# A change to a kernel

A Trainium2 kernel in raw Bass. Each change is traced through the code before it is run; then its result is given, and at the end why.

## The inputs

From the reference program:

~~~python
D_MODEL = 1024
BATCH = 1
SEQ = 256
DEPTH = 1
MIX_WIDTH = D_MODEL
SGU_GROUPS = 4
SGU_CH = D_MODEL // 8
SGU_WIDTH = SGU_GROUPS * SGU_CH
CHUNK = 128
DIFF_HEADS = 4
DIFF_QK_DIM = D_MODEL // 16
DIFF_V_DIM = 2 * DIFF_QK_DIM
DIFF_QK_WIDTH = DIFF_HEADS * 2 * DIFF_QK_DIM
DIFF_WIDTH = DIFF_HEADS * DIFF_V_DIM
Q_BLOCK = 128
IN_WIDTH = 2 * SGU_WIDTH + 2 * DIFF_QK_WIDTH + DIFF_WIDTH
MEM_LEN = 256
MEM_HEADS = 4
MEM_HEAD_DIM = D_MODEL // MEM_HEADS
MEM_WIDTH = MEM_HEADS * MEM_HEAD_DIM
N_GROUPS = 4
EXPERTS_PER_GROUP = 8
N_EXPERTS = N_GROUPS * EXPERTS_PER_GROUP
TOP_K = 2
D_EXPERT = D_MODEL // 2
EXPERT_BLOCK = 128
RMS_EPS = 1e-6
LN_EPS = 1e-5
N_MIXERS = 2
ATT_HEADS = 8
ATT_HEAD_DIM = D_MODEL // ATT_HEADS
MOBA_BLOCK = 256
MOBA_TOPK = 3
MOBA_QUERY_CHUNK = 32
MLSTM_HEADS = 8
MLSTM_DV = D_MODEL // MLSTM_HEADS
MLSTM_DQK = MLSTM_DV // 2
MLSTM_CHUNK = 64
GATE_SOFTCAP = 15.0
D_FF = 4 * D_MODEL
N_ATTN_LAYERS = (DEPTH + N_MIXERS - 1) // N_MIXERS
def setup_inputs(seed=0):
    out = dict(first_inputs(seed))
    for name, value in second_inputs(seed + 1).items():
        if name != "x":
            out[name + "_2"] = value
    return out
def setup_inputs(seed=0):
    import zlib
    import numpy as np
    out = dict(_drawn_inputs(seed))
    spreads = {}
    factors = {'sgu_ln_b': 3.914,
     'lambda_k1': 4.558,
     'lambda_q2': 4.616,
     'norm_xq': 2.844,
     'norm_mem': 3.618,
     'b_router_group': 50.016,
     'b_router_expert': 30.916,
     'norm_ffn': 3.055}
    for name, (base, spread) in spreads.items():
        noise = np.random.default_rng([zlib.crc32(name.encode()), seed]).standard_normal(out[name].shape)
        drawn = base * np.exp(spread * noise) if base else spread * noise
        out[name] = __import__('jax').numpy.asarray(drawn.astype(out[name].dtype))
    for name, factor in factors.items():
        out[name] = (out[name] * factor).astype(out[name].dtype)
    return out
~~~

## The kernel

This version passes the check below. Parts that the changes do not touch are left out, as marked.

~~~python
import math
import concourse.bass as bass
from concourse import mybir
F32 = mybir.dt.float32
I32 = mybir.dt.int32
F32R = mybir.dt.float32r
BF16 = mybir.dt.bfloat16
ALU = mybir.AluOpType
ACT = mybir.ActivationFunctionType
AX = mybir.AxisListType.X
P = 128
PIECE = 4096
# ... lines 13 to 15 left out
TILE = 8192
FOUR = 4
# ... lines 18 to 21 left out
class Count:
    def __init__(self, nc, name, order):
        self.sem = nc.alloc_semaphore(name)
        self.value = {}
        self.made = 0
        for key in order:
            self.value[key] = len(self.value) + 1
    def at(self, key):
        return self.sem, self.value[key]
    def inc(self, key):
        self.made += 1
        assert self.value[key] == self.made, key
        return self.sem, 1
# ... lines 35 to 38 left out
    def inc(self):
        self.made += 1
        return self.sem, 1
    def last(self):
        return self.sem, self.made
class Banks:
    def __init__(self, nc, plan, prefix):
        turn, kept, self.bank = list(range(8)), {}, {}
        uses = [[] for _ in range(8)]
        for word in plan.split():
# ... lines 49 to 62 left out
    def freed(self, name):
        return self.free[self.bank[name]].at(name)
    def inc(self, name):
        return self.free[self.bank[name]].sem, 1
# ... lines 67 to 72 left out
    def inc(self, name):
        if name not in self.sems:
            self.sems[name] = self.nc.alloc_semaphore("load_" + name)
        return self.sems[name], 16
# ... lines 77 to 86 left out
    def at(self, name, experts):
        return self.sems[name], experts + self.AHEAD
    def inc(self, name):
        return self.sems[name], 1
# ... lines 91 to 104 left out
mt2@4 mt3@5 mo2@6 mo3@7 fT00@4 fT01@5 logT0@6 fT10@4 fT11@5 logits@6 logT1@7
# ... lines 106 to 109 left out
pT00@4 pT01@5 pT10@6 pT11@7 +v0.0 +v0.1 -v0.0 -v0.1 q0 r1 k0 q1 s0 s1 k1 q2 t0 t1 s2 s3 k2 a0 a1
q3 t2 t3 s4 s5 k3 a2 a3 +v1.0@4 +v1.1@5 t4 t5 s6 s7 +o.0.0@0 +o.0.1@1 +o.1.0@2 +o.1.1@3 -v1.0 -v1.1
a4@6 a5@7 t6@4 t7@5 a6@6 a7@7 -o.0.0 -o.0.1 -o.1.0 -o.1.1
fT00@4 fT01@5 fT10@6 fT11@7 f0 f1 r2 f2 f3 f4 f5 f6 f7 f8 f9 f10 f11 f12 f13 f14@0 f15@7
+y.0.0@0 +y.0.1@1 +y.1.0@2 +y.1.1@3
"""
def build_program(nc, a, out):
    _, S, D = a["x"].shape
    NH = S // P
    KC = D // P
# ... lines 120 to 133 left out
    assert (S, D, M, CHUNK, DE, KC, NH) == (256, 1024, 256, 128, 512, 8, 2)
    HALF = KC // 2
# ... lines 136 to 139 left out
    PE, DVE, SC, POOL, SP = nc.tensor, nc.vector, nc.scalar, nc.gpsimd, nc.sync
    at = -(-nc.sbuf_base // 32) * 32
# ... lines 142 to 157 left out
    gains = nc.alloc_sbuf_tensor("gains", [P, 6, KC], F32)
# ... lines 159 to 179 left out
    lanes2, parts2 = pieces(3, 4, 5, 6), weight_parts("w2", slot_at(0), slot_at(0) + 2 * TILE)
    parts2.append([rounded(f"w2_{part}2", UNIT, slot_at(7) + k * TILE) for k, part in enumerate(("high", "low"))])
    def columns(w, i):
        return w.rearrange("(c p) n -> p c n", p=P)[:, :, 256 * i:256 * (i + 1)]
    def half_rows(w, j, i):
        return w.rearrange("(c p) n -> p c n", p=P)[:, HALF * i:HALF * (i + 1), 512 * j:512 * (j + 1)]
# ... lines 186 to 201 left out
    second = {
        "v0.0": half_rows(w_qkv, 4, 0), "v0.1": half_rows(w_qkv, 4, 1), "q0": columns(w_qkv, 0),
# ... lines 204 to 212 left out
    order1, order2 = list(first), list(second)
    w_first, w_second = a["w_gate_up_first"], a["w_gate_up_second"]
    def buffers(order, alone, three_from=None):
        of, before, held, turn, turns = {}, {}, {}, 0, (0, 1)
        for u in order:
            if u == three_from:
                turn, turns = 2, (0, 1, 3)
            b = 2 if u in alone else turns[turn % len(turns)]
            turn += u not in alone
            of[u], before[u], held[b] = b, alone.get(u, held.get(b)), u
        return of, before
    buffer1, buffer2 = buffers(order1, {"om3": "qm3"}, "km0"), buffers(order2, {"o3": None})
    w_down = a["w_down"]
    loads = Loads(nc)
    lane1_sem = [nc.alloc_semaphore(f"first_lane{i}") for i in range(len(lanes1))]
    lane2_sem = [nc.alloc_semaphore(f"second_lane{i}") for i in range(len(lanes2))]
    slot_sem = [nc.alloc_semaphore(f"expert_slot{i}") for i in range(RING)]
    high1 = Count(nc, "first_high", order1)
    split1 = Count(nc, "first_split", order1)
# ... lines 232 to 240 stand in the diff
    bank1 = Banks(nc, FIRST_BANKS, "first_")
    consts = Count(nc, "constants", ("zero", "ones", "half", "ident", "dist", "alibi", "iota", "tri1", "tri", "rank"))
    squares = Count(nc, "squares", ("h0", "h1", "mem0", "mem1", "xq0", "xq1", "ffn0", "ffn1", "zr0", "zr1", "z0", "z1", "pre0", "pre1"))
    meansq = Count(nc, "mean_square", ("h0", "h1", "mem0", "mem1", "sgu", "o0", "o1", "xq0", "xq1", "ffn0", "ffn1",
                                       "p0", "p1", "a0", "a1", "pre0", "pre1", "y0", "y1"))
    rstd = Count(nc, "rstd", ("h0", "h1", "mem0", "mem1", "sgu", "o0", "o1", "xq0", "xq1", "ffn0", "ffn1", "p0", "z0", "p1",
                              "z1", "a0", "a1", "pre0", "pre1", "y0", "y1"))
    rows_v = Count(nc, "scaled_rows_v", ("mem0", "mem1", "xq0", "xq1"))
    rows_s = Count(nc, "scaled_rows_s", ("mem0", "mem1", "xq0", "xq1", "ffn0", "ffn1", "x0", "x1"))
    turned = Count(nc, "turned", [f"hT{h}{c}" for h in range(2) for c in range(2)] + ["rh"]
                   + [f"memT{h}{c}" for h in range(2) for c in range(2)]
                   + ["sguw", "oT0", "oT1"]
                   + [f"{t}{h}{c}" for t in ("xqT", "fT", "pT") for h in range(2) for c in range(2)] + ["r1"]
                   + [f"eT{h}{c}" for h in range(2) for c in range(2)] + ["r2"])
    norm_wide = Count(nc, "norm_wide", ("h0", "h1", "r10", "r11", "r20", "r21"))
    z_gained = Count(nc, "final_gained", ("columns", 0, 1))
    t_high = Count(nc, "turned_high", [f"hT{h}{c}" for c in range(2) for h in range(2)]
                   + [f"memT{h}{c}" for h in (1, 0) for c in range(2)]
                   + [f"xqT{h}{c}" for h in range(2) for c in range(2)]
                   + [f"pT{h}{c}" for c in range(2) for h in range(2)]
                   + [f"eT{h}{c}" for h in range(2) for c in range(2)])
    heads = [f"d{u}" for u in range(8)] + [f"m{h}" for h in range(MH)] + [f"a{h}" for h in range(H2)]
    scored = Count(nc, "scored", heads)
    negmax = Count(nc, "negmax", heads)
    exped = Count(nc, "exped", [u for u in heads if u[0] != "m"])
    softened = Count(nc, "softened", heads)
    probs_turned = Count(nc, "probs_turned", heads)
    applied = Count(nc, "applied", heads)
    head_high = Count(nc, "head_high", heads[8:])
    vnorm = Count(nc, "v_centred", (0, 1))
    vgain = Count(nc, "v_gained", ("m0", 0, "m1", 1))
    masked = Count(nc, "sgu_masked", ("sguw",))
    u_gelu = Count(nc, "u_gelu", ("u0", "u1"))
    gate_mm = Count(nc, "sgu_multiplied", (0, 1))
    sgu_high = Count(nc, "sgu_high", (0, 1))
    mixed = Count(nc, "mixed_sgu", (0, 1))
    o_copied = Count(nc, "o_copied", (0, 1))
    o_scaled = Count(nc, "o_scaled", (0, 1))
    o_high = Count(nc, "o_high", (0, 1))
    lam_done = Count(nc, "lambda", ("sums", "minus", "neg", "subln"))
    lam_exp = Count(nc, "lambda_exp", ("exp",))
# ... lines 282 to 289 left out
    G_MIX, G_XQ, G_MEM, G_FFN, G_PRE2, G_FFN2 = range(6)
# ... lines 291 to 339 left out
    wr = R[:, 0:KC * NR].rearrange("p (c n) -> p c n", c=KC)
# ... lines 341 to 350 left out
    hot1, hot2, el2 = tile3(784, EPG), tile3(800, EPG), tile3(816, EPG)
    wsel, asel = tile3(832, EPG), tile3(848, EPG)
    logT = R[0:NR, 928:928 + NH * P].rearrange("p (h t) -> p h t", h=NH)
    rows_high_low = [tok(rounded("rows_high", 2048, arena_at + TILE)), tok(rounded("rows_low", 2048, arena_at + 6 * TILE))]
    def half_words(name, at_, n):
        return nc.alloc_sbuf_tensor_at(name, [P, n], BF16, offset=arena_at + 3 * TILE + 4 * at_)[:, :]
    tri16, ones16 = half_words("tri16", 1184, P), half_words("ones16", 1248, P)
    assigned = half_words("assigned", 1312, NH * NE).rearrange("p (h n) -> p h n", h=NH)
    def open_bank(plan, name):
        if before := plan.before(name):
            PE.wait_ge(*before)
        return banks[plan.bank[name]]
    def keep_busy(bank, n):
        for _ in range(n):
            PE.matmul(bank[:, 0:P], ones[:, :], ones[:, :], start=True, stop=True, skip_group_check=True)
    def three(o, lhs, rhs, start, stop):
        (lh, ll), (rh, rl) = lhs, rhs
# ... lines 368 to 374 stand in the diff
        order = [(n, k) for n in range(2) for k in range(KC)]
        if ready:
            order.sort(key=lambda nk: nk[1] // HALF)
        for n, k in order[pairs]:
# ... lines 379 to 384 stand in the diff
            last.then_inc(*unit.inc(u))
    def rows(u, plan, split, unit, early, parts, buffer, x, into, first_row, n_rows, closing, ready=None,
             halves=(0, 1), row_ready=None, closed=None):
        if not row_ready:
            PE.wait_ge(*split.at(u))
        w = [t[:, :].rearrange("p (c n) -> p c n", c=n_rows) for t in parts[buffer[0][u]]]
        for h in halves:
            if ready:
                PE.wait_ge(*ready[h])
            for j, name in enumerate(into[h]):
                for c in range(n_rows):
                    f = first_row + c
                    if row_ready and h == halves[0]:
                        PE.wait_ge(*row_ready[c])
                    last = three(banks[plan.bank[name]][:, :], [t[:, f, h * P:(h + 1) * P] for t in x],
                                 [t[:, c, 512 * j:512 * (j + 1)] for t in w], f == 0, closing and c == n_rows - 1)
                if closed and closing and j == 0:
                    last.then_inc(*closed.inc(name))
            last.then_inc(*(early.inc(u) if h == 0 else unit.inc(u)))
    def turn(plan, tag, ready, count_tag=None, src=XN, halves=(0, 1)):
        s = src.rearrange("t h (c p) -> t h c p", p=P)
        for h in halves:
            for r in ready[h]:
                PE.wait_ge(*r)
            for c4 in range(2):
                bank = open_bank(plan, f"{tag}{h}{c4}")
                for c in range(4):
                    last = PE.transpose(bank[:, c * P:(c + 1) * P], s[:, h, 4 * c4 + c, :], ident[:, :])
                last.then_inc(*turned.inc(f"{count_tag or tag}{h}{c4}"))
    def round_high(u, order, lanes, lane_sem, parts, buffer, high, unit):
        n = order.index(u)
        SC.wait_ge(lane_sem[n % len(lanes)], 16 * (n // len(lanes) + 1))
        if buffer[1][u]:
            SC.wait_ge(*unit.at(buffer[1][u]))
        SC.activation(parts[buffer[0][u]][0][:, :], lanes[n % len(lanes)], ACT.Copy).then_inc(*high.inc(u))
    def evacuate(plan, name, dst, scale=1.0, func=None):
        SC.activation(dst, banks[plan.bank[name]][:, :], func or ACT.Copy, scale=scale).then_inc(*plan.inc(name))
    def evacuate_part(plan, name, dst):
        SC.activation(dst, banks[plan.bank[name]][:, 0:dst.shape[1]], ACT.Copy).then_inc(*plan.inc(name))
    def turned_highs(plan, tag, h, dst, gain, count_tag=None, groups=(0, 1)):
        for c4 in groups:
            name = f"{count_tag or tag}{h}{c4}"
            SC.wait_ge(*turned.at(name))
            for c in range(4):
                k = 4 * c4 + c
                last = SC.activation(dst[:, k, h * P:(h + 1) * P],
                                     banks[plan.bank[f"{tag}{h}{c4}"]][:, c * P:(c + 1) * P], ACT.Copy,
                                     scale=gains[:, gain, k:k + 1])
            last.then_inc(*t_high.inc(name))
    def square_sum(src, dump, name, s):
        SC.activation(dump, src, ACT.Square, scale=ROOT_D, accum_out=s).then_inc(*squares.inc(name))
    def scale_half(tag, h, dst, src):
        SC.wait_ge(*rstd.at(f"{tag}{h}"))
        SC.activation(dst[:, h, 512:1024], src[:, h, 512:1024], ACT.Copy, scale=stat(tag, h)).then_inc(*rows_s.inc(f"{tag}{h}"))
    def take_low(u, order, lanes, parts, buffer, high, split):
        n = order.index(u)
# ... lines 441 to 456 stand in the diff
        DVE.wait_ge(*squares.at(name))
        DVE.tensor_scalar(r, r, RMS_EPS, None, ALU.add).then_inc(*meansq.inc(name))
        DVE.wait_ge(*rstd.at(name))
        DVE.tensor_scalar(dst[:, h, 0:512], src[:, h, 0:512], r, None, ALU.mult).then_inc(*rows_v.inc(name))
    def rsqrt(name, s):
        POOL.wait_ge(*meansq.at(name))
        POOL.tensor_tensor(s, s, minus_half[:, 0:s.shape[1]], ALU.pow).then_inc(*rstd.inc(name))
    def load_first(u):
        n = order1.index(u)
        if n >= len(lanes1):
            SP.wait_ge(*split1.at(order1[n - len(lanes1)]))
        c = first[u].shape[1]
        SP.dma_start(lanes1[n % len(lanes1)].rearrange("p (c n) -> p c n", c=c),
                     first[u]).then_inc(lane1_sem[n % len(lanes1)], 16)
    def load_row(name, src):
        SP.dma_start(bc[:, :], src.partition_broadcast(P).rearrange("q l n -> q (l n)")).then_inc(*loads.inc(name))
    def first_sync():
# ... lines 474 to 481 left out
        for half, name in enumerate(("sgu_ln_g", "sgu_ln_b")):
            SP.dma_start(bc[:, 512 * half:512 * (half + 1)],
# ... lines 484 to 490 left out
        for i in (G_MEM, G_XQ, G_FFN, G_PRE2, G_FFN2):
# ... lines 492 to 510 left out
    def first_gpsimd():
        POOL.memset(ident[:, :], 0.0).then_inc(*consts.inc("zero"))
        POOL.memset(ones[:, :], 1.0).then_inc(*consts.inc("ones"))
        POOL.memset(minus_half, -0.5).then_inc(*consts.inc("half"))
# ... lines 515 to 552 left out
    def first_tensor():
        def f(u, x, ready=(), pairs=slice(0, 2 * KC)):
            features(u, bank1, split1, unit1, parts1, buffer1, x, ready, pairs)
        def r(u, x, into, first_row, n_rows, closing, ready=None, halves=(0, 1)):
            rows(u, bank1, split1, unit1, early1, parts1, buffer1, x, into, first_row, n_rows, closing, ready, halves)
        def out_rows(tag, x, unit, ready=None, halves=(0, 1)):
            into = [[f"{tag}.{h}.{j}" for j in range(2)] for h in range(NH)]
            if unit == 0:
# ... lines 561 to 563 left out
            r(f"{tag}{unit}", x, into, 2 * unit, 2, unit == 3, ready, halves)
# ... lines 565 to 567 left out
        def diff_scores(u):
# ... lines 569 to 573 left out
            for i, name in enumerate((f"s{u}a", f"s{u}b")):
                rows_ = slice(i * DQK, (i + 1) * DQK)
# ... lines 576 to 621 left out
        def logits_turned(h):
            PE.wait_ge(*bank1.freed(f"fT{h}0"))
            PE.wait_ge(*bank1.freed(f"fT{h}1"))
            bank = open_bank(bank1, f"logT{h}")
            for k in range(KC):
                last = PE.matmul(bank[0:NR, 0:P], wr[:, k, :], XT[:, k, h * P:(h + 1) * P], start=k == 0,
                                 stop=k == KC - 1)
# ... lines 629 to 642 left out
        def mem_apply(h):
            pT = scratch(h).rearrange("p (k q) -> p k q", q=S)
# ... lines 645 to 649 left out
            for c in range(2):
                for kb in range(M // P):
                    o = h * MHD + c * P
                    last = PE.matmul(bank[:, c * S:(c + 1) * S], vm[:, kb, o:o + P], pT[:, kb, :],
# ... lines 654 to 658 left out
        for half in range(2):
            u = f"v.{half}"
            rows(u, bank1, split1, unit1, early1, parts1, buffer1, hT, [["v.0"], ["v.1"]], 4 * half, 4, half == 1,
                 [bank1.freed(f"hT{h}{half}") for h in range(NH)],
                 row_ready=[row_split.at(f"{u}{c}") for c in range(3)] + [split1.at(u)])
        f("u0", hT)
        bank = open_bank(bank1, "rh")
# ... lines 666 to 673 left out
        bank = open_bank(bank1, "sguw")
# ... lines 675 to 679 left out
        r("val.0", hT, [["val.0"], ["val.1"]], 0, 4, False, halves=(0,))
        diff_scores(0)
        r("val.0", hT, [["val.0"], ["val.1"]], 0, 4, False, halves=(1,))
# ... lines 683 to 695 left out
        f("km0", memT, pairs=slice(0, KC))
# ... lines 697 to 699 left out
        f("km0", memT, pairs=slice(KC, 2 * KC))
# ... lines 701 to 716 left out
        f("km3", memT, pairs=slice(0, 11))
        o_turn(0)
        f("km3", memT, pairs=slice(11, 2 * KC))
        PE.wait_ge(*bank1.freed("oT0"))
        out_rows("out", mixedT, 2, halves=(0,))
        o_turn(1)
        out_rows("out", mixedT, 3, halves=(0,))
        PE.wait_ge(*bank1.freed("oT1"))
        out_rows("out", mixedT, 2, halves=(1,))
        out_rows("out", mixedT, 3, halves=(1,))
        open_pair("vm0")
        for half in range(2):
            r(f"vm0.{half}", memT, [["vm0.0"], ["vm0.1"]], 4 * half, 4, half == 1)
# ... lines 730 to 755 left out
        out_rows("om", omT, 2, halves=(0,))
        PE.wait_ge(*bank1.freed("mo3"))
        out_rows("om", omT, 3, halves=(0,))
        out_rows("om", omT, 2, halves=(1,))
        x2 = [(bank1.freed(f"om.{h}.0"), bank1.freed(f"om.{h}.1")) for h in range(NH)]
        turn(bank1, "fT", x2, src=X, halves=(0,))
        out_rows("om", omT, 3, halves=(1,))
        PE.wait_ge(*loads.after("router", 3))
        logits_turned(0)
        turn(bank1, "fT", x2, src=X, halves=(1,))
# ... lines 766 to 776 left out
        bank = open_bank(bank1, "ranks")
# ... lines 778 to 784 left out
    def first_scalar():
# ... lines 786 to 790 left out
        def rows_high(u):
            n = order1.index(u)
            SC.wait_ge(lane1_sem[n], 16)
            for c in range(4):
                o = slice(512 * c, 512 * (c + 1))
                done = row_high.inc(f"{u}{c}") if c < 3 else high1.inc(u)
                SC.activation(parts1[buffer1[0][u]][0][:, o], lanes1[n][:, o], ACT.Copy).then_inc(*done)
        def feature_out(u, dst, scale=1.0, func=None):
            SC.wait_ge(*unit1.at(u))
            evacuate(bank1, u, dst, scale, func)
# ... lines 801 to 839 left out
        turned_highs(bank1, "hT", 0, hT[0], G_MIX, groups=(0,))
        turned_highs(bank1, "hT", 1, hT[0], G_MIX, groups=(0,))
        rows_high("v.0")
        turned_highs(bank1, "hT", 0, hT[0], G_MIX, groups=(1,))
        turned_highs(bank1, "hT", 1, hT[0], G_MIX, groups=(1,))
# ... lines 845 to 866 left out
        turned_highs(bank1, "memT", 1, memT[0], G_MEM)
        turned_highs(bank1, "memT", 0, memT[0], G_MEM)
# ... lines 869 to 928 left out
        turned_highs(bank1, "xqT", 0, xqT[0], G_XQ)
        turned_highs(bank1, "xqT", 1, xqT[0], G_XQ)
# ... lines 931 to 959 left out
        SC.dma_start(wr, a["w_router"].rearrange("p (c n) -> p c n", c=KC)).then_inc(*loads.inc("router"))
# ... lines 961 to 964 left out
        def token_chunks(h):
            SC.wait_ge(*turned.at(f"fT{h}1"))
            for c in range(4):
                k = 4 + c
                last = SC.activation(XT[:, k, h * P:(h + 1) * P], banks[bank1.bank[f"fT{h}1"]][:, c * P:(c + 1) * P],
                                     ACT.Copy, scale=gains[:, G_FFN, k:k + 1])
            last.then_inc(*bank1.inc(f"fT{h}1"))
# ... lines 972 to 992 left out
    def first_vector():
        def low(u):
            take_low(u, order1, lanes1, parts1, buffer1, high1, split1)
        def features_out(u, dst, scale):
            DVE.wait_ge(*unit1.at(u))
            DVE.wait_ge(*bank1.freed("rh"))
            DVE.scalar_tensor_tensor(out=dst, in0=banks[bank1.bank[u]][:, :].rearrange("p (n t) -> p n t", t=S),
                                     scalar=scale, in1=row_h.rearrange("p (n t) -> p n t", n=1).to_broadcast([P, 2, S]),
                                     op0=ALU.mult, op1=ALU.mult).then_inc(*bank1.inc(u))
        def rows_lows(u):
            n, p = order1.index(u), parts1[buffer1[0][u]]
            for c in range(4):
                o = slice(512 * c, 512 * (c + 1))
# ... lines 1006 to 1067 left out
        def mem_low(h):
            DVE.wait_ge(*head_high.at(f"m{h}"))
            c = slice(2 * h, 2 * h + 2)
# ... lines 1071 to 1078 left out
        def token_chunks(h):
            DVE.wait_ge(*turned.at(f"fT{h}0"))
            DVE.tensor_tensor(XT[:, 0:4, h * P:(h + 1) * P],
                              banks[bank1.bank[f"fT{h}0"]][:, :].rearrange("p (c t) -> p c t", c=4),
                              gains[:, G_FFN, 0:4].unsqueeze(2).to_broadcast([P, 4, P]),
                              ALU.mult).then_inc(*bank1.inc(f"fT{h}0"))
# ... lines 1085 to 1096 left out
        turned_lows(bank1, "hT", 0, hT, G_MIX, groups=(0,))
        rows_lows("v.0")
        turned_lows(bank1, "hT", 1, hT, G_MIX, groups=(0,))
        for h in range(NH):
            turned_lows(bank1, "hT", h, hT, G_MIX, groups=(1,))
# ... lines 1102 to 1128 left out
        turned_lows(bank1, "memT", 1, memT, G_MEM)
# ... lines 1130 to 1144 left out
        turned_lows(bank1, "memT", 0, memT, G_MEM)
# ... lines 1146 to 1162 left out
        for n in range(NH):
            DVE.wait_ge(*sgu_high.at(n))
            o = slice(n * P, (n + 1) * P)
# ... lines 1166 to 1191 left out
        for qb in range(NH):
# ... lines 1193 to 1196 left out
            o = slice(qb * P, (qb + 1) * P)
# ... lines 1198 to 1209 left out
        turned_lows(bank1, "xqT", 0, xqT, G_XQ)
        turned_lows(bank1, "xqT", 1, xqT, G_XQ)
# ... lines 1212 to 1243 left out
    def over_groups(dst, sel, h):
        return DVE.tensor_tensor(dst.rearrange("p (g e) -> p g e", g=NG),
# ... lines 1246 to 1297 left out
        DVE.scalar_tensor_tensor(out=el2, in0=hot1, scalar=-3.0e38, in1=el, op0=ALU.mult, op1=ALU.add).then_inc(*own_v.inc())
# ... lines 1299 to 1316 left out
        DVE.scalar_tensor_tensor(out=place, in0=ranks[:, 0:2 * NE].rearrange("p (h n) -> p h n", h=NH), scalar=1.0,
                                 in1=assigned, op0=ALU.add, op1=ALU.mult).then_inc(*own_v.inc())
# ... lines 1319 to 1349 left out
    XTE = [arena[i][:, 0:KC * FOUR * SLOTS].rearrange("p (c s) -> p c s", c=KC) for i in (2, 0)]
# ... lines 1351 to 1363 left out
    NPIECES = KC // 2
    K4 = DE // P
    def gather(q, four, p, bank, width=FOUR * SLOTS):
# ... lines 1367 to 1388 left out
    def gate_up(q, n, place, buffer, e, half, chunks_=range(KC // 2)):
        xs = XTE[buffer][:, :, e * SLOTS:(e + 1) * SLOTS]
        wgu = piece(place).rearrange("p (c m n) -> p m c n", c=KC // 2, m=2)
        for c in chunks_:
            k = half * KC // 2 + c
            for t in range(JT):
                last = PE.matmul(GU[t * SLOTS:(t + 1) * SLOTS, 0:NGU], xs[:, k, :],
                                 wgu[:, :, c, t * (DE // JT):(t + 1) * (DE // JT)], start=k == 0, stop=k == KC - 1,
                                 tile_position=(0, t * SLOTS), skip_group_check=True)
        if KC // 2 - 1 in chunks_:
            last.then_inc(*q.inc("gate_up" if half else "gate_up_first"))
# ... lines 1400 to 1432 left out
    def xT_even_out(q, four, p, buffer, gate_up_read, width=FOUR * SLOTS):
        SC.wait_ge(*q.at("piece", NPIECES * four + p + 1))
        SC.wait_ge(*q.at("gate_up", gate_up_read))
        for c in range(2):
            k = 2 * p + c
            last = SC.activation(XTE[buffer][:, k, 0:width], GATH[:, c * width:(c + 1) * width], ACT.Copy,
# ... lines 1439 to 1448 left out
    def y_high_out(q, n, b, odd, turned_, scattered, halves_done=None):
# ... lines 1450 to 1452 left out
        for i in range(JT):
            p, t = slice(i * SLOTS, (i + 1) * SLOTS), i ^ odd
# ... lines 1455 to 1483 left out
    def xT_odd_out(q, four, p, buffer, bank, gate_up_read, width=FOUR * SLOTS):
# ... lines 1485 to 1487 left out
        DVE.tensor_tensor(XTE[buffer][:, 2 * p:2 * p + 2, 0:width],
# ... lines 1489 to 1501 left out
    def y_low_out(q, n, b, odd, halves_done=None, first_low=None):
        for i in range(JT):
# ... lines 1504 to 1507 left out
            p, t = slice(i * SLOTS, (i + 1) * SLOTS), i ^ odd
# ... lines 1509 to 1536 left out
    def tensor_step(n):
        s, four, buffer, pair, odd = n % FOUR, n // FOUR, n // FOUR % 2, n // 2, n % 2
# ... lines 1539 to 1549 left out
        if n == 1:
            gate_up(q, n, first, buffer, s, 0, (0, 1)).then_inc(quarters, 1)
            gate_up(q, n, first, buffer, s, 0, (2, 3))
        else:
            gate_up(q, n, first, buffer, s, 0)
        PE.wait_ge(place_sem[second], value_second)
        if n == 1:
            gate_up(q, n, second, buffer, s, 1, (0, 1)).then_inc(quarters, 1)
            gate_up(q, n, second, buffer, s, 1, (2, 3))
        else:
            gate_up(q, n, second, buffer, s, 1)
# ... lines 1561 to 1598 left out
    def load_half(place, src, half):
        words = slice(half * PIECE // 2, (half + 1) * PIECE // 2)
# ... lines 1601 to 1698 left out
    round_high("v0.0", order2, lanes2, lane2_sem, parts2, buffer2, high2, unit2)
    y_high_out(q, NE - 1, LAST % 3, 1, NE, LAST, last_rows_high)
    round_high("v0.1", order2, lanes2, lane2_sem, parts2, buffer2, high2, unit2)
# ... lines 1702 to 1704 left out
    take_low("v0.0", order2, lanes2, parts2, buffer2, high2, split2)
    def load_second(u):
        n = order2.index(u)
        if n >= len(lanes2):
            SP.wait_ge(*split2.at(order2[n - len(lanes2)]))
# ... lines 1710 to 1713 left out
    for u in order2[0:2]:
        load_second(u)
    SP.wait_ge(*q.at("gate_up_first", NE - 2))
    for u in order2[2:4]:
# ... lines 1718 to 1721 left out
    for u in order2[4:6]:
        load_second(u)
    for u in order2[6:8]:
        load_second(u)
    engines = (PE, DVE, SC, POOL, SP)
    for engine in engines:
# ... lines 1728 to 1780 left out
        for engine in engines:
# ... lines 1782 to 1796 left out
        for engine in engines:
# ... lines 1798 to 1805 left out
    bank2 = Banks(nc, SECOND_BANKS, "second_")
    xT2 = [chunks(rounded("xT_high", 2048, arena_at + 2 * TILE)), chunks(rounded("xT_low", 2048, slot_at(2)))]
# ... lines 1808 to 1818 left out
    def second_sync():
        load_second(order2[8])
        SP.wait_ge(*z_gained.at(1))
        load_row("mix_post", a["norm_mix_post_2"])
        for u in order2[9:25]:
# ... lines 1824 to 1826 left out
        for u in order2[25:]:
            load_second(u)
        for h in range(NH):
            for j in range(2):
                o = slice(512 * j, 512 * (j + 1))
                SP.wait_ge(*added.at(f"y{h}{j}"))
                SP.dma_start(out[0, h * P:(h + 1) * P, o], X[:, h, o]).then_inc(stored, 16)
        SP.wait_ge(stored, 16 * NH * 2)
    def second_gpsimd():
        for h in range(NH):
            rsqrt(f"p{h}", small[:, 20 + h:21 + h])
            r1 = small[:, 16 + 2 * h:17 + 2 * h]
            POOL.tensor_tensor(r1, r1, minus_half[:, 0:1], ALU.pow).then_inc(*rstd.inc(f"z{h}"))
        rsqrt("a0", small[:, 16:17])
        rsqrt("a1", small[:, 18:19])
        rsqrt("pre0", stat("pre", 0))
        rsqrt("pre1", stat("pre", 1))
# ... lines 1844 to 1854 stand in the diff
                for h in halves:
                    for j in range(2):
                        open_bank(bank2, f"{tag}.{h}.{j}")
            r(f"{tag}{unit}", x, into, 2 * unit, 2, unit == of - 1, halves=halves, closed=closed2)
        def own_scores(h):
            if h % 2 == 0:
                PE.wait_ge(*bank2.freed(f"q{h // 2}"))
                PE.wait_ge(*bank2.freed(f"k{h // 2}"))
            bank = open_bank(bank2, f"s{h}")
            for qb in range(NH):
                nk = (qb + 1) * P
                last = PE.matmul(bank[:, qb * S:qb * S + nk], q2T[:, h, qb * P:(qb + 1) * P], k2T[:, h, 0:nk],
                                 start=True, stop=True)
            last.then_inc(*scored.inc(f"a{h}"))
        def own_turn(h):
            sc = scratch(h)
            PE.wait_ge(*softened.at(f"a{h}"))
# ... lines 1872 to 1875 left out
        def own_apply(h):
            pT = scratch(h)
# ... lines 1878 to 1882 left out
            hd = slice(h * DH2, (h + 1) * DH2)
            PE.matmul(bank[:, 0:S], v2[:, 0, hd], pT[:, 0:S], start=True, stop=False)
            PE.matmul(bank[:, P:S], v2[:, 1, hd], pT[:, S:S + P], start=False, stop=True).then_inc(*applied.inc(f"a{h}"))
        def open_pair(tag):
            for h in range(NH):
                open_bank(bank2, f"{tag}.{h}")
        def turn_sum(tag, h, src, ready, count_tag):
            for c4 in range(2):
                PE.wait_ge(*ready[c4])
                bank = open_bank(bank2, f"{tag}{h}{c4}")
                for c in range(4):
                    o = (4 * c4 + c) * P
                    last = PE.transpose(bank[:, c * P:(c + 1) * P], src[:, h, o:o + P], ident[:, :])
                last.then_inc(*turned.inc(f"{count_tag}{h}{c4}"))
        def turn_norms(r):
            bank = open_bank(bank2, r)
            for h in range(NH):
                PE.wait_ge(*norm_wide.at(f"{r}{h}"))
                last = PE.transpose(bank[:, h * P:(h + 1) * P], wide[r][:, h * P:(h + 1) * P], ident[:, :])
            last.then_inc(*turned.inc(r))
# ... lines 1903 to 1911 stand in the diff
        f("q1", xT2)
        own_scores(0)
        own_scores(1)
        f("k1", xT2)
        f("q2", xT2)
        own_turn(0)
        own_turn(1)
        own_scores(2)
        own_scores(3)
        f("k2", xT2)
        own_apply(0)
        own_apply(1)
        f("q3", xT2)
        own_turn(2)
        own_turn(3)
        own_scores(4)
        own_scores(5)
        f("k3", xT2)
# ... lines 1930 to 1932 left out
        r("v1.0", xT2, [["v1.0"], ["v1.1"]], 0, 4, False)
# ... lines 1934 to 1937 left out
        r("v1.1", xT2, [["v1.0"], ["v1.1"]], 4, 4, True)
        PE.wait_ge(*bank2.freed("a1"))
        out_rows("o", o_parts, 0, 4)
        own_apply(4)
        own_apply(5)
        own_turn(6)
        own_turn(7)
        PE.wait_ge(*bank2.freed("a3"))
        out_rows("o", o_parts, 1, 4)
        own_apply(6)
        own_apply(7)
        PE.wait_ge(*bank2.freed("a4"))
        PE.wait_ge(*bank2.freed("a5"))
        out_rows("o", o_parts, 2, 4, (0,))
        PE.wait_ge(*bank2.freed("a6"))
        PE.wait_ge(*bank2.freed("a7"))
        out_rows("o", o_parts, 3, 4, (0,))
        out_rows("o", o_parts, 2, 4, (1,))
        out_rows("o", o_parts, 3, 4, (1,))
# ... lines 1957 to 1963 stand in the diff
            PE.wait_ge(*sq_low.at(i))
            out_rows("y", hid, i, NF)
    def second_scalar():
        def high(u):
            round_high(u, order2, lanes2, lane2_sem, parts2, buffer2, high2, unit2)
        def part_square(tag, h, j, name):
            SC.activation(tok(arena[4 if tag == "a" else 2])[:, h, 512 * j:512 * (j + 1)], banks[bank2.bank[name]][:, :], ACT.Square,
                          scale=ROOT_D, accum_out=small[:, 16 + 2 * h + j:17 + 2 * h + j]).then_inc(*part_sq.inc(f"{tag}{h}{j}"))
        def part_squares(tag, h, names):
            for j in range(2):
                part_square(tag, h, j, names[j])
        def z_copy(b):
            evacuate(bank2, f"z{b}", XN[:, b // 2, 512 * (b % 2):512 * (b % 2 + 1)])
        def z_squares(name, h, src, dump, s):
            square_sum(src[:, h, :], tok(dump)[:, h, :], f"{name}{h}", s)
        def norm_row(r):
            SC.wait_ge(*turned.at(r))
# ... lines 1981 to 1992 left out
            SC.activation(scratch(h)[:, 0:3 * P], banks[bank2.bank[f"t{h}"]][:, 0:3 * P], ACT.Copy).then_inc(*bank2.inc(f"t{h}"))
        def own_out(h):
            SC.wait_ge(*applied.at(f"a{h}"))
            SC.activation(o_parts[0][:, h, :], banks[bank2.bank[f"a{h}"]][:, 0:S], ACT.Copy).then_inc(*head_high.inc(f"a{h}"))
        def squared_high(i):
            kept, square = scratch(2 * (i % 2)), scratch(2 * (i % 2) + 1)
            SC.wait_ge(*bank2.freed(f"f{i}"))
            if i >= 2:
                SC.wait_ge(*sq_low.at(i - 2))
            SC.activation(square, kept, ACT.Square)
            SC.activation(hidden_parts[0][:, 512 * i:512 * (i + 1)], kept, ACT.Square).then_inc(*sq_high.inc(i))
        SC.wait_ge(tokens0_scattered, 1)
        z_copy(0)
        z_copy(1)
        SC.wait_ge(*q.at("scattered", NE // 2))
        z_copy(3)
        SC.wait_ge(*z_gained.at("columns"))
        for c4 in range(2):
            for h in range(NH):
                turned_highs(bank2, "pT", h, xT2[0], G_PRE2, groups=(c4,))
        for h in range(NH):
            SC.wait_ge(*bank2.freed(f"z{2 * h}"))
            SC.wait_ge(*bank2.freed(f"z{2 * h + 1}"))
            z_squares("zr", h, XN, arena[3], small[:, 16 + 2 * h:17 + 2 * h])
        high("q0")
        SC.wait_ge(*z_gained.at(0))
        z_squares("z", 0, X, arena[4], small[:, 20:21])
        SC.wait_ge(*z_gained.at(1))
        z_squares("z", 1, X, arena[4], small[:, 21:22])
        high("k0")
        for h in range(NH):
            SC.wait_ge(*rstd.at(f"z{h}"))
            SC.wait_ge(*squares.at(f"z{h}"))
            SC.activation(X[:, h, :], X[:, h, :], ACT.Copy, scale=small[:, 16 + 2 * h:17 + 2 * h]).then_inc(*rows_s.inc(f"x{h}"))
        norm_row("r1")
        high("q1")
        high("k1")
        high("q2")
        own_exp(0)
# ... lines 2032 to 2050 left out
        own_turn_out(4)
        own_turn_out(5)
        own_exp(6)
        own_exp(7)
        high("o1")
        high("o2")
        own_turn_out(6)
        own_turn_out(7)
        own_out(4)
        own_out(5)
        high("o3")
        own_out(6)
        own_out(7)
        high("f0")
        for h, whole in ((0, early2), (1, unit2)):
            SC.wait_ge(*closed2.at(f"o.{h}.0"))
            part_square("a", h, 0, f"o.{h}.0")
            SC.wait_ge(*whole.at("o3"))
            part_square("a", h, 1, f"o.{h}.1")
        turned_highs(bank2, "fT", 0, xT2[0], G_FFN2, "eT")
        turned_highs(bank2, "fT", 1, xT2[0], G_FFN2, "eT")
        high("f1")
        for h in range(NH):
            SC.wait_ge(*added.at(f"a{h}1"))
            square_sum(X[:, h, :], XN[:, h, :], f"pre{h}", stat("pre", h))
        high("f2")
        norm_row("r2")
        for i in range(NF):
            if i + 3 < NF:
                high(f"f{i + 3}")
            else:
                high(f"y{i + 3 - NF}")
            squared_high(i)
        for i in range(3, NF):
            high(f"y{i}")
        for h, whole in ((0, early2), (1, unit2)):
            SC.wait_ge(*closed2.at(f"y.{h}.0"))
            part_square("y", h, 0, f"y.{h}.0")
            SC.wait_ge(*whole.at(f"y{NF - 1}"))
            part_square("y", h, 1, f"y.{h}.1")
    def second_vector():
        def low(u):
            take_low(u, order2, lanes2, parts2, buffer2, high2, split2)
        def gained(tag, into, h, names):
            s = small[:, 16 + 2 * h:18 + 2 * h]
            for j in range(2):
                o = slice(512 * j, 512 * (j + 1))
# ... lines 2098 to 2101 left out
                DVE.tensor_tensor(into[:, h, o], banks[bank2.bank[names[j]]][:, :], bc[:, o],
# ... lines 2103 to 2112 left out
        def features_out(u, dst, scale):
            DVE.wait_ge(*unit2.at(u))
            DVE.wait_ge(*bank2.freed("r1"))
            DVE.scalar_tensor_tensor(out=dst, in0=banks[bank2.bank[u]][:, :].rearrange("p (n t) -> p n t", t=S),
# ... lines 2117 to 2158 left out
        def add_post(tag, h, of):
            DVE.wait_ge(*rstd.at(f"{tag}{h}"))
            for j in range(2):
                o = slice(512 * j, 512 * (j + 1))
# ... lines 2163 to 2165 left out
        def value_out(j, h):
            DVE.wait_ge(*(early2 if h == 0 else unit2).at(f"v{j}.1"))
# ... lines 2168 to 2170 left out
        def norm_kept(i):
            if i >= 2:
                DVE.wait_ge(*sq_high.at(i - 2))
            DVE.wait_ge(*unit2.at(f"f{i}"))
            DVE.scalar_tensor_tensor(
                out=scratch(2 * (i % 2)).rearrange("p (n t) -> p n t", t=S),
                in0=banks[bank2.bank[f"f{i}"]][:, :].rearrange("p (n t) -> p n t", t=S), scalar=0.0,
                in1=row["r2"].rearrange("p (n t) -> p n t", n=1).to_broadcast([P, 2, S]), op0=ALU.max,
                op1=ALU.mult).then_inc(*bank2.inc(f"f{i}"))
        def squared_low(i):
            DVE.wait_ge(*sq_high.at(i))
            o = slice(512 * i, 512 * (i + 1))
            DVE.tensor_tensor(hidden_parts[1][:, o], scratch(2 * (i % 2) + 1), hidden_parts[0][:, o].bitcast(F32),
                              ALU.subtract).then_inc(*sq_low.inc(i))
        DVE.wait_ge(*loads.after("gain_final", 1))
        DVE.wait_ge(*loads.after("gains", 4))
        DVE.tensor_tensor(gains[:, G_PRE2, :], gains[:, G_PRE2, :], gains[:, G_FINAL, :],
                          ALU.mult).then_inc(*z_gained.inc("columns"))
        DVE.wait_ge(*q.at("scattered", NE // 2))
        DVE.tensor_scalar(XN[:, 1, 0:512], banks[2][:, :], 1.0, None, ALU.mult).then_inc(*bank2.inc("z2"))
# ... lines 2191 to 2197 stand in the diff
        z_gain(0)
        z_gain(1)
        low("q0")
        z_mean(0)
        z_mean(1)
        widen("r1", 0, small[:, 20:21])
        widen("r1", 1, small[:, 21:22])
        value_out(0, 0)
        value_out(0, 1)
        low("k0")
        features_out("q0", q2T[:, 0:2, :], QSCALE)
        low("q1")
        features_out("k0", k2T[:, 0:2, :], 1.0)
        low("k1")
        own_soft_a(0)
        own_soft_a(1)
        features_out("q1", q2T[:, 2:4, :], QSCALE)
# ... lines 2215 to 2244 left out
        value_out(1, 0)
        value_out(1, 1)
        low("o1")
        low("o2")
        own_low(4)
        own_low(5)
        low("o3")
        own_low(6)
        own_low(7)
        low("f0")
        DVE.wait_ge(*loads.after("mix_post", 1))
        DVE.wait_ge(*applied.at("a7"))
        DVE.wait_ge(*rows_s.at("x1"))
        gained("a", XN, 0, ["o.0.0", "o.0.1"])
        add_post("a", 0, "o")
        gained("a", XN, 1, ["o.1.0", "o.1.1"])
# ... lines 2261 to 2267 stand in the diff
            DVE.wait_ge(*squares.at(f"pre{h}"))
            DVE.tensor_scalar(r, r, RMS_EPS, None, ALU.add).then_inc(*meansq.inc(f"pre{h}"))
        for h in range(NH):
            widen("r2", h, stat("pre", h))
        low("f2")
        DVE.wait_ge(*bank2.freed("r2"))
        for i in range(NF):
            norm_kept(i)
            if i + 3 < NF:
                low(f"f{i + 3}")
            else:
                low(f"y{i + 3 - NF}")
            squared_low(i)
        for i in range(3, NF):
            low(f"y{i}")
        DVE.wait_ge(*loads.after("ffn_post", 1))
# ... lines 2284 to 2296 left out
def kernel(**inputs):
# ... lines 2298 to 2310 left out
    for name, rows_ in (("w_gate_up_first", slice(0, middle)), ("w_gate_up_second", slice(middle, None))):
# ... lines 2312 to 2321 left out
~~~

## The check

Each version is built for the chip and then run in the instruction-level simulator with its race detector on. The run must end, and the outputs must be finite and agree with the reference within bounds. A version can fail by a data race, a semaphore race, a deadlock, NaN or inf, wrong values, a read of memory that it has not written, or a refusal by the build. The simulator fills memory that was never written with NaN and refuses most reads of bytes that still belong to an earlier tile.

## Change 1, to the kernel above

~~~diff
--- before.py
+++ after.py
@@ -232,9 +232,11 @@
     unit1 = Count(nc, "first_multiplied", order1)
     row_high = Count(nc, "first_row_high", [f"{u}{c}" for u in ("v.0", "v.1") for c in range(3)])
     row_split = Count(nc, "first_row_split", [f"{u}{c}" for u in ("v.0", "v.1") for c in range(3)])
+    chunks_after = {"v0.0": "pT00", "f0": "eT10"}
     early1 = Count(nc, "first_tokens0", [u for u in order1 if u[:2] in ("v.", "va", "ou", "vm", "om")])
     high2 = Count(nc, "second_high", order2)
-    split2 = Count(nc, "second_split", order2)
+    split2 = Count(nc, "second_split", [n for u in order2
+                                        for n in [u] + [f"{chunks_after[u]}.{c}" for c in range(3) if u in chunks_after]])
     unit2 = Count(nc, "second_multiplied", order2)
     closed2 = Count(nc, "second_first_bank", [f"{t}.{h}.0" for t in "oy" for h in range(2)])
     early2 = Count(nc, "second_tokens0", [u for u in order2 if u[0] in "voy"])
@@ -368,7 +370,7 @@
         PE.matmul(o, lh, rh, start=start, stop=False, skip_group_check=True)
         PE.matmul(o, lh, rl, start=False, stop=False, skip_group_check=True)
         return PE.matmul(o, ll, rh, start=False, stop=stop, skip_group_check=True)
-    def features(u, plan, split, unit, parts, buffer, x, ready=(), pairs=slice(0, 2 * KC)):
+    def features(u, plan, split, unit, parts, buffer, x, ready=(), pairs=slice(0, 2 * KC), chunk_ready=None):
         PE.wait_ge(*split.at(u))
         w = [t[:, :].rearrange("p (c n) -> p c n", c=KC) for t in parts[buffer[0][u]]]
         bank = open_bank(plan, u) if pairs.start == 0 else banks[plan.bank[u]]
@@ -379,6 +381,8 @@
             if ready and n == 0 and k % HALF == 0:
                 for name in ready[k // HALF]:
                     PE.wait_ge(*plan.freed(name))
+            if chunk_ready and n == 0 and k < HALF:
+                PE.wait_ge(*chunk_ready[k])
             last = three(bank[:, n * S:(n + 1) * S], [t[:, k, n * P:(n + 1) * P] for t in w],
                          [t[:, k, :] for t in x], (n, k) == (0, 0) if ready else k == 0, k == KC - 1)
         if pairs.stop == 2 * KC:
@@ -441,16 +445,19 @@
         DVE.wait_ge(*high.at(u))
         p = parts[buffer[0][u]]
         DVE.tensor_tensor(p[1][:, :], lanes[n % len(lanes)], p[0][:, :].bitcast(F32), ALU.subtract).then_inc(*split.inc(u))
-    def turned_lows(plan, tag, h, dst, gain, count_tag=None, groups=(0, 1)):
+    def turned_lows(plan, tag, h, dst, gain, count_tag=None, groups=(0, 1), chunk_low=None):
         high, low = dst
         for c4 in groups:
-            DVE.wait_ge(*t_high.at(f"{count_tag or tag}{h}{c4}"))
+            name = f"{count_tag or tag}{h}{c4}"
+            DVE.wait_ge(*t_high.at(name))
             for c in range(4):
                 k = 4 * c4 + c
                 o = slice(h * P, (h + 1) * P)
                 last = DVE.scalar_tensor_tensor(
                     out=low[:, k, o], in0=banks[plan.bank[f"{tag}{h}{c4}"]][:, c * P:(c + 1) * P],
                     scalar=gains[:, gain, k:k + 1], in1=high[:, k, o].bitcast(F32), op0=ALU.mult, op1=ALU.subtract)
+                if chunk_low and c4 == 0 and c < 3:
+                    last.then_inc(*chunk_low.inc(f"{name}.{c}"))
             last.then_inc(*plan.inc(f"{tag}{h}{c4}"))
     def mean_and_scale(tag, h, dst, src):
         name, r = f"{tag}{h}", stat(tag, h)
@@ -1844,11 +1851,11 @@
         rsqrt("y0", small[:, 16:17])
         rsqrt("y1", small[:, 18:19])
     def second_tensor():
-        def f(u, x, ready=()):
-            features(u, bank2, split2, unit2, parts2, buffer2, x, ready)
-        def r(u, x, into, first_row, n_rows, closing, ready=None, halves=(0, 1), closed=None):
+        def f(u, x, ready=(), chunk_ready=None):
+            features(u, bank2, split2, unit2, parts2, buffer2, x, ready, chunk_ready=chunk_ready)
+        def r(u, x, into, first_row, n_rows, closing, ready=None, halves=(0, 1), closed=None, row_ready=None):
             rows(u, bank2, split2, unit2, early2, parts2, buffer2, x, into, first_row, n_rows, closing, ready, halves,
-                 closed=closed)
+                 row_ready, closed)
         def out_rows(tag, x, unit, of, halves=(0, 1)):
             into = [[f"{tag}.{h}.{j}" for j in range(2)] for h in range(NH)]
             if unit == 0:
@@ -1903,9 +1910,12 @@
         for h in range(NH):
             turn_sum("pT", h, XN, [bank2.freed(f"z{2 * h + j}") for j in range(2)], "pT")
         open_pair("v0")
-        for half in range(2):
-            r(f"v0.{half}", xT2, [["v0.0"], ["v0.1"]], 4 * half, 4, half == 1,
-              [bank2.freed(f"pT{h}{half}") for h in range(NH)])
+        v0 = [["v0.0"], ["v0.1"]]
+        PE.wait_ge(*split2.at("v0.0"))
+        r("v0.0", xT2, v0, 0, 4, False, halves=(0,),
+          row_ready=[split2.at(f"pT00.{c}") for c in range(3)] + [bank2.freed("pT00")])
+        r("v0.0", xT2, v0, 0, 4, False, [None, bank2.freed("pT10")], halves=(1,))
+        r("v0.1", xT2, v0, 4, 4, True, [bank2.freed(f"pT{h}1") for h in range(NH)])
         f("q0", xT2)
         turn_norms("r1")
         f("k0", xT2)
@@ -1957,7 +1967,11 @@
         for h in range(NH):
             turn_sum("fT", h, X, [added.at(f"a{h}{j}") for j in range(2)], "eT")
         for i in range(NF):
-            f(f"f{i}", xT2, (("fT00", "fT10"), ("fT01", "fT11")) if i == 0 else ())
+            if i == 0:
+                f("f0", xT2, (("fT00",), ("fT01", "fT11")),
+                  [split2.at(f"eT10.{c}") for c in range(3)] + [bank2.freed("fT10")])
+            else:
+                f(f"f{i}", xT2)
             if i == 1:
                 turn_norms("r2")
         for i in range(NF):
@@ -2191,7 +2205,8 @@
         DVE.wait_ge(*z_gained.at("columns"))
         for c4 in range(2):
             for h in range(NH):
-                turned_lows(bank2, "pT", h, xT2, G_PRE2, groups=(c4,))
+                turned_lows(bank2, "pT", h, xT2, G_PRE2, None, (c4,),
+                            split2 if (h, c4) == (0, 0) else None)
             if c4 == 0:
                 low("v0.1")
         DVE.wait_ge(*loads.after("norm_final", 1))
@@ -2261,7 +2276,8 @@
         add_post("a", 1, "o")
         for c4 in range(2):
             for h in range(NH):
-                turned_lows(bank2, "fT", h, xT2, G_FFN2, "eT", groups=(c4,))
+                turned_lows(bank2, "fT", h, xT2, G_FFN2, "eT", (c4,),
+                            split2 if (h, c4) == (1, 0) else None)
         low("f1")
         for h in range(NH):
             r = stat("pre", h)
~~~

### Trace

1. The hunks in order.
- Hunk 1: adds `chunks_after`; `split2` gains keys `pT00.0..2` after `v0.0` and `eT10.0..2` after `f0`.
- Hunks 2 and 3: `features` takes `chunk_ready` and PE waits on `chunk_ready[k]` for `n == 0`, `k < HALF`.
- Hunk 4: `turned_lows` takes `chunk_low`; the DVE ops `c = 0..2` of group 0 increment it.
- Hunk 5: `f` and `r` of `second_tensor` pass `chunk_ready` and `row_ready` on.
- Hunk 6: the `v0` projection becomes three calls; banks `v0.0`, `v0.1`, `pT00`, `pT10`, `pT01`, `pT11`; buffers `xT2`, `parts2`.
- Hunk 7: `f0` waits on `fT00`, then on `eT10.c` and `fT10`, then on `fT01`, `fT11`.
- Hunks 8 and 9: the DVE passes `split2` as `chunk_low` for `pT` (h 0, c4 0) and `fT` (h 1, c4 0).

2. The key list. For `u` in `chunks_after` the comprehension yields `[u, X.0, X.1, X.2]`, otherwise `[u]`; `chunks_after[u]` is evaluated only where the filter holds. `order2` starts `"v0.0"`, `"v0.1"`, `"q0"`. Values: `v0.0`=1, `pT00.0`=2, `pT00.1`=3, `pT00.2`=4, `v0.1`=5, `q0`=6. Every later key moves by 3, and those after `f0` by 6. The printed waits, `split.at(u)` and `split2.at(order2[n - len(lanes2)])`, look values up by key and follow the shift.

3. Does the trace order satisfy `assert self.value[key] == self.made`? `take_low("v0.0", ...)` is traced before `second_vector`: made 1. In `second_vector`, c4=0, h=0: `name = "pT00"`, increments `pT00.0`, `.1`, `.2`: made 2, 3, 4. h=1 has `chunk_low` None. Then `low("v0.1")`: made 5, as listed. Later `low("f0")` gives some value m. Between it and the `fT` loop stand `gained` and `add_post`, whose printed lines touch no `split2`; some of their lines are left out. At c4=0, h=1, `count_tag` is `"eT"`, so `name = "eT10"`: m+1, m+2, m+3. `low("f1")` is m+4; the printed DVE order `low("f0")`, `low("f1")`, `low("f2")` matched `order2` under the same assert. The keys agree.

4. Argument positions. `turned_lows(bank2, "pT", h, xT2, G_PRE2, None, (c4,), split2 ...)` maps to `count_tag`, `groups`, `chunk_low`. `rows(..., ready, halves, row_ready, closed)` matches the signature `ready=None, halves=(0, 1), row_ready=None, closed=None`. `out_rows` passes `closed=closed2` by keyword. `features` keeps the default `pairs` of 0 to 16.

5. Does one instruction carry two increments? In `turned_lows`, ops c=0,1,2 carry the `split2` increment; `last` after the loop is c=3 and carries only `plan.inc`. One each.

6. Can different increments meet a `split2` wait? All printed increments come from `take_low` and `turned_lows`, both on the DVE, each attached to the producing instruction. The Trainium skill, "PSUM — Partial Sum Buffer", states that the VectorE queue is strict FIFO and that an update attached to an engine instruction fires at its completion. So value 2 means `v0.0` low and chunk 0 are done, value 3 adds chunk 1, and so on: each value has one producer.

7. First `v0.0` call, h=0. `row_ready` is set, so `rows` skips its weight wait; `PE.wait_ge(*split2.at("v0.0"))` replaces it. `into[0] = ["v0.0"]`, j=0. Trip c=0: wait `split2 >= 2`, read `xT2[*][:, 0, 0:128]`. The low part is written by the op that makes 2. The high part is written by `turned_highs`, covered by `DVE.wait_ge(*t_high.at("pT00"))` ahead of that op. c=1, c=2 wait for 3, 4 and read chunks 1, 2. c=3 waits `bank2.freed("pT00")`, incremented by the op that writes `low[:, 3, 0:128]`. Meanwhile the DVE writes later chunks, and columns 128:256 for h=1: disjoint bytes. `start` is `f == 0`, true once. The end increments `early2` key `v0.0`.

8. PSUM beside that call. PE now writes the bank of `v0.0` while the DVE still reads `pT00@4`. Same bank? `open_pair("v0")` still opens `v0.0` and `v0.1` with `plan.before`. The plan text reads `pT00@4 pT01@5 pT10@6 pT11@7 +v0.0 +v0.1`; the parser is left out. If `v0.0` shared bank 4, `open_bank` would wait for its earlier user to be freed; otherwise the banks differ. ACT and DVE on bank 4 remain ordered by `t_high`.

9. What did the old wait `freed("pT00")` carry besides chunk readiness? It ordered PE after everything the DVE did up to op c=3. The first matmul now follows op c=0. Only ops c=1..3 drop out, and those write `low[:, 1..3, 0:128]`, each awaited before its read. Earlier DVE work, such as the `z2` copy, is still behind value 2.

10. Second call, h=1: `row_ready` None, so `split2 >= 1` again, then `ready[1] = freed("pT10")`; `ready[0]`, None, is never indexed. It reads chunks 0..3, columns 128:256, into bank `v0.1`, and increments `unit2` key `v0.0`. Third call: `split2 >= 5`, `freed("pT01")`, `freed("pT11")`, rows 4..7, closing; increments `early2` then `unit2` for `v0.1`. Matmul order and counter order equal the old loop's.

11. `f0`. `PE.wait_ge(split2.at("f0"))` needs m. `ready` is non-empty, so the sort gives (0,0..3), (1,0..3), (0,4..7), (1,4..7). The moving operand `t[:, k, :]` spans 256 tokens, both halves. (0,0): `freed("fT00")` covers h=0 chunks 0..3, high through `t_high("eT00")`; `split2 >= m+1` covers h=1 chunk 0, high through `t_high("eT10")`. (0,1), (0,2): m+2, m+3. (0,3): `freed("fT10")`. (1,0..3) follow those waits in program order. (0,4): `ready[1]`, `fT01` and `fT11`; `k < HALF` is false, so `chunk_ready` (length 4) is not over-indexed. (1,7) increments `unit2`.

12. Accumulation of `f0`. `start` remains `(n, k) == (0, 0)`: one clearing matmul for the bank, with n=1 in columns 256:512 finding its bits clear. The Trainium skill, "PSUM — Partial Sum Buffer", gives this as valid for disjoint columns. Flags are unchanged by the diff.

13. Bank of `f0` against the DVE's reads of `fT10@6`, `fT01@5`, `fT11@7`. `open_bank(plan, "f0")` still runs with `pairs.start == 0`. The `fT` names hold 4 to 7 until freed; whichever bank `f0` has, its previous user is awaited by `plan.before`. The allocation lines are left out. In the old code `f0` already ran before `fT01` and `fT11` were freed; only the overlap with ops c=1..3 on bank 6 is new.

14. Deadlock? The producers of `pT00.c` need `t_high("pT00")`, which needs `turned("pT00")`, issued by `turn_sum` before the PE waits. The same holds for `eT10.c` and `turn_sum("fT", ...)`. SP's `load_second` waits on keys whose shifted values need the chunk increments, which precede them in DVE order anyway; no new edge arises. `low("f1")` follows the chunk ops as before. No semaphore, buffer or operand is added; the largest `split2` value grows by 6.

15. Weighing. No fault follows from the printed lines. The asserts hold, each new wait has a single ordered producer, and the numerical sequence is unchanged. The riskiest new access is the `f0` matmul at (0,0), reading `xT2[1][:, 0, 0:256]` while the DVE still writes chunks 1..3; it is closed by `PE.wait_ge(*chunk_ready[k])` together with `freed("fT00")`. The remaining uncertainty is the unprinted bank parser. The forecast is that this version passes.

Verdict before the run: it passes the check (chance of passing: 90 in 100).

### Result

The version passed the check. It also gave the right result on a Trainium2 chip.

## Why change 1 passed

A near version failed with a data race:

~~~text
PsumBankConflict: PSUM bank conflict (core 0): DVE READ(bank4) and the earlier Activation READ(bank4) both use PSUM bank 4, partitions 0-31, and nothing orders them: the earlier instruction is Activation instruction #349 and engine DVE is only synchronized with Activation instructions through #346.
Prior Instruction I-8018 : ACT Activation out=[dt.float32r@xT_high_5874_set+768:[[2048, 128], [1, 128]]] in=[dt.float32@bank4_set+384:[[512, 128], [1, 128]], 0, dt.float32@gains_set+35:[[48, 128], [1, 1]], 0] func=ActivationFunctionType.Copy  update:S[turned_high]++1
[cut]
~~~

From that version to this one (the hunks that bear on the fault; 5 others are left out):

~~~diff
--- before.py
+++ after.py
@@ -435,6 +435,4 @@
                                      banks[plan.bank[f"{tag}{h}{c4}"]][:, c * P:(c + 1) * P], ACT.Copy,
                                      scale=gains[:, gain, k:k + 1])
-                if by_chunk and c4 == 0 and c < 3:
-                    last.then_inc(*t_high.inc(f"{name}.{c}"))
             last.then_inc(*t_high.inc(name))
     def square_sum(src, dump, name, s):
@@ -451,10 +449,7 @@
         high, low = dst
         for c4 in groups:
-            name, by_chunk = f"{count_tag or tag}{h}{c4}", chunk_low and c4 == 0
-            if not by_chunk:
-                DVE.wait_ge(*t_high.at(name))
+            name = f"{count_tag or tag}{h}{c4}"
+            DVE.wait_ge(*t_high.at(name))
             for c in range(4):
-                if by_chunk:
-                    DVE.wait_ge(*t_high.at(f"{name}.{c}" if c < 3 else name))
                 k = 4 * c4 + c
                 o = slice(h * P, (h + 1) * P)
~~~

The change releases TensorE chunk by chunk, on `split2` keys `pT00.c` and `eT10.c`, but leaves the two readers of each transposed PSUM bank in series. The line that does this is `DVE.wait_ge(*t_high.at(name))` ahead of the `c` loop in `turned_lows`: `turned_highs` increments that key only on its last activation (c=3), so all four ScalarE reads of the bank end before the first VectorE read.

The near version waited on `t_high.at(f"{name}.{c}")` per chunk. VectorE could then read chunk 0 of `pT00@4` after the first activation, with three still to run. The message shows this: `I-8018` reads `bank4_set+384` (c=3, 3×128) with `gains_set+35` (`G_PRE2` = 4, 4×8+3), and DVE was synchronized only through #346, three instructions before #349, likely the c=0 activation.

The deciding rule is in the message and in the Trainium skill, "PSUM — Partial Sum Buffer": two engines on one bank and quadrant collide even when both only read, and even at disjoint columns. TensorE's early reads of `xT2` are in SBUF, and each follows the increment of the op that wrote its low chunk. The near version on a chip: not run.

The trace in hindsight. Step 8 held the deciding fact: "ACT and DVE on bank 4 remain ordered by `t_high`". It got one line and covered bank 4 only; the same wait protects `fT10@6`, which step 11 used only for the high part. Step 15 ranked the SBUF read of `f0` as riskiest, whereas the near version broke on the ScalarE and VectorE pair in PSUM.

Steps 3, 8 and 13 rested on left-out lines: `gained` and `add_post`, and the bank parser. The pass settles, for the build and the simulated run, that the `split2` asserts hold and that `v0.0` and `f0` meet no bank still being read.

To carry over. When a wait on a whole PSUM bank is split into per-chunk waits, check that each new early access is in SBUF or in another bank or quadrant. Two engines reading disjoint columns of one bank and quadrant still need a wait that covers the first engine's last read.
